# A change to a kernel

A Trainium2 kernel in Tile for eight cores. Each change is traced through the code before it is run; then its result is given, and at the end why.

## The inputs

From the reference program:

~~~python
D_MODEL = 1024
BATCH = 1
SEQ = 512
DEPTH = 1
HEAD_DIM = 64
SSD_HEADS = 16
SSD_D_INNER = SSD_HEADS * HEAD_DIM
SSD_GROUPS = 4
SSD_STATE = 128
SSD_CONV = 4
SSD_CHUNK = 128
CONV_CH = SSD_D_INNER + 2 * SSD_GROUPS * SSD_STATE
ATT_HEADS = 16
ATT_D = ATT_HEADS * HEAD_DIM
DILATED_PATTERNS = ((128, 1), (512, 4), (2048, 16))
MIX_WIDTH = SSD_D_INNER + ATT_D
IN_PROJ_WIDTH = SSD_D_INNER + CONV_CH + SSD_HEADS + 3 * ATT_D
D_FF = 4 * D_MODEL
N_MOD = 6
EPS = 1e-6
kernel_name = 'hybrid_ssd_dilated_attn_block'
_first_inputs = setup_float32
~~~

The reference program's inputs, by name, type and shape, before any split over the cores:

~~~text
x: bfloat16 [1, 512, 1024]
c: bfloat16 [1, 1024]
norm1_w: bfloat16 [1, 1024]
norm2_w: bfloat16 [1, 1024]
w_ada: bfloat16 [1, 1024, 6144]
b_ada: bfloat16 [1, 6144]
w_in: bfloat16 [1, 1024, 6160]
conv_w: bfloat16 [1, 4, 2048]
conv_b: bfloat16 [1, 2048]
dt_bias: bfloat16 [1, 16]
a_log: bfloat16 [1, 16]
d_skip: bfloat16 [1, 16]
ssd_norm_w: bfloat16 [1, 1024]
q_norm_w: bfloat16 [1, 64]
k_norm_w: bfloat16 [1, 64]
attn_norm_w: bfloat16 [1, 1024]
w_out: bfloat16 [1, 2048, 1024]
w_ff1: bfloat16 [1, 1024, 4096]
w_ff2: bfloat16 [1, 4096, 1024]
~~~

## The kernel

This version passes the check below.

~~~python
from concourse import mybir
import concourse.bass as bass
A = mybir.AluOpType
F = mybir.ActivationFunctionType
X = mybir.AxisListType.X
bf = mybir.dt.bfloat16
f32 = mybir.dt.float32
f16 = mybir.dt.float16
i32 = mybir.dt.int32
u16 = mybir.dt.uint16
RG = [list(range(8))]
EPS = 1e-6
NEG = -1.0e30
def input_shard_spec():
    eight = ("core_a", "core_b", "hbm")
    return {
        "ssd_norm_w": (None, eight),
        "attn_norm_w": (None, eight),
        "dt_bias": (None, eight),
        "a_log": (None, eight),
        "d_skip": (None, eight),
        "w_out": (None, None, "hbm"),
        "w_ff1": (None, None, eight),
        "w_ff2": (None, None, "hbm"),
    }
def kernel(tc, ins, outs):
    nc = tc.nc
    V, S, G, T = nc.vector, nc.scalar, nc.gpsimd, nc.tensor
    out = outs[0]
    from contextlib import ExitStack
    es = ExitStack()
    pool = es.enter_context(tc.sbuf_pool(name="sb", bufs=1))
    wk = es.enter_context(tc.sbuf_pool(name="wk", bufs=2))
    ps = es.enter_context(tc.psum_pool(name="ps", bufs=1))
    early = es.enter_context(ExitStack())
    early.enter_context(tc.manual_schedule(engines={mybir.EngineType.PE, mybir.EngineType.DVE, mybir.EngineType.Activation}))
    S.preload_act_table_set("natural_log_exp_and_others")
    def bank(tag, shape=(128, 512), dt=f32, name=None):
        nb = {"big": 3, "tok": 3, "sm": 2}[tag]
        return ps.tile(list(shape), dt, tag=tag, bufs=nb, name=name or tag)
    def after(inst, src):
        tc.add_manual_dep(
            inst.ins, src.ins.name,
            mybir.DependencyInfo(mybir.DependencyClass.Sync, mybir.DependencyReason.DATA),
            reason="hold the load",
        )
    D = nc.sync
    prm = pool.tile([10, 128], bf, name="prm")
    prc = pool.tile([8, 128], bf, name="prc")
    prn = pool.tile([31, 128], bf, name="prn")
    w_ada = ins["w_ada"][0]
    b_ada = ins["b_ada"][0]
    w_in = ins["w_in"][0]
    xin = pool.tile([128, 4, 1024], bf, name="xin", tag="r0")
    def load_x(tb):
        D.dma_start(out=xin[:, tb, :], in_=ins["x"][0, tb * 128 : tb * 128 + 128, :])
    D.dma_start(out=prc[:, :], in_=ins["c"][0].rearrange("(k p) -> k p", p=128))
    for tb in range(4):
        load_x(tb)
    D.dma_start(out=prm[0:8, :], in_=ins["norm1_w"][0].rearrange("(k p) -> k p", p=128))
    pid = D.partition_id()
    c128 = pid * 128
    grp = pid // 2
    wad = pool.tile([128, 8, 256], bf, name="wad", tag="r4")
    D.dma_start(out=wad[:], in_=w_ada[:, bass.ds(pid * 256, 256)].rearrange("(k p) n -> p k n", p=128))
    D.dma_start(out=prm[8:10, :], in_=b_ada[bass.ds(pid * 256, 256)].rearrange("(j n) -> j n", j=2))
    D.dma_start(out=prn[27:31, :], in_=b_ada[bass.ds(pid * 512 + 2048, 512)].rearrange("(j n) -> j n", j=4))
    wch = pool.tile([128, 3, 8, 128], bf, name="wch")
    def load_ch(j, off):
        return D.dma_start(out=wch[:, j, :, :], in_=w_in[:, bass.ds(off, 128)].rearrange("(k p) n -> p k n", p=128))
    wtok = pool.tile([128, 2, 8, 2, 128], bf, name="wtok")
    def load_tok(j, off):
        return D.dma_start(out=wtok[:, j // 2, :, j % 2, :], in_=w_in[:, bass.ds(c128 + off, 128)].rearrange("(k p) n -> p k n", p=128))
    load_tok(0, 3088)
    load_tok(1, 4112)
    cw = ins["conv_w"][0]
    cb_ = ins["conv_b"]
    D.dma_start(out=prn[0:4, :], in_=cw[:, bass.ds(c128, 128)])
    D.dma_start(out=prn[4:8, :], in_=cw[:, bass.ds(grp * 128 + 1024, 128)])
    D.dma_start(out=prn[8:12, :], in_=cw[:, bass.ds(grp * 128 + 1536, 128)])
    D.dma_start(out=prn[12:13, :], in_=cb_[:, bass.ds(c128, 128)])
    D.dma_start(out=prn[13:15, :], in_=cb_[0].rearrange("(s n) -> s n", s=4)[2:4, bass.ds(grp * 128, 128)])
    hpar = pool.tile([128, 3, 2], bf, name="hpar")
    pooled = []
    for o, n_ in ((17, "q_norm_w"), (18, "k_norm_w")):
        pooled.append(G.dma_start(out=prn[o : o + 1, :].rearrange("o (d n) -> o d n", d=2), in_=ins[n_][:, :].unsqueeze(1).to_broadcast([1, 2, 64])))
    pooled.append(G.dma_start(out=prn[15:16, :], in_=ins["ssd_norm_w"][:, :]))
    pooled.append(G.dma_start(out=prn[16:17, :], in_=ins["attn_norm_w"][:, :]))
    pooled.append(G.dma_start(out=prn[19:27, :], in_=ins["norm2_w"][0].rearrange("(k p) -> k p", p=128)))
    for o, n_ in enumerate(("dt_bias", "a_log", "d_skip")):
        pooled.append(G.dma_start(out=hpar[:, o, :], in_=ins[n_][:, :].partition_broadcast(128)))
    held = [load_ch(0, c128 + 1024), load_ch(1, grp * 128 + 2048), load_tok(2, 5136), load_ch(2, grp * 128 + 2560)]
    wdt = pool.tile([128, 8, 2], bf, name="wdt")
    held.append(D.dma_start(out=wdt[:], in_=w_in[:, bass.ds(pid * 2 + 3072, 2)].rearrange("(k p) n -> p k n", p=128)))
    held.append(load_tok(3, 0))
    wae = pool.tile([128, 8, 512], bf, name="wae", tag="r1")
    big = [held[-2], held[-1]]
    for q in range(2):
        big.append(D.dma_start(
            out=wae[:, q * 4 : q * 4 + 4, :],
            in_=w_ada[q * 512 : q * 512 + 512, bass.ds(pid * 512 + 2048, 512)].rearrange("(k p) n -> p k n", p=128),
        ))
    xown = pool.tile([128, 512], bf, name="xown")
    D.dma_start(out=xown[:], in_=ins["x"][0, bass.ds(grp * 128, 128), bass.ds((pid % 2) * 512, 512)])
    wo = [pool.tile([128, 8, 512], bf, name=f"wo{q}") for q in range(2)]
    wov = ins["w_out"][0].rearrange("(k p) n -> p k n", p=128)
    for q in (1, 0):
        for e in range(2):
            big.append(D.dma_start(out=wo[q][:, e * 4 : e * 4 + 4, :], in_=wov[:, q * 8 + e * 4 : q * 8 + e * 4 + 4, :]))
    w1 = pool.tile([128, 8, 512], bf, name="w1")
    w1v = ins["w_ff1"][0].rearrange("(k p) n -> p k n", p=128)
    for e in range(2):
        big.append(D.dma_start(out=w1[:, e * 4 : e * 4 + 4, :], in_=w1v[:, e * 4 : e * 4 + 4, :]))
    w2 = pool.tile([128, 8, 4, 512], bf, name="w2")
    w2v = ins["w_ff2"][0].rearrange("(r j p) n -> p r j n", p=128, j=4)
    for j in range(4):
        for e in range(2):
            big.append(D.dma_start(out=w2[:, e * 4 : e * 4 + 4, j, :], in_=w2v[:, e * 4 : e * 4 + 4, j, :]))
    for a_, b_ in zip(big, big[2:]):
        after(b_, a_)
    idf = pool.tile([128, 128], f32, name="idf")
    G.memset(idf[:], 1.0)
    G.affine_select(out=idf[:], in_=idf[:], pattern=[[-1, 128]], compare_op=A.is_equal, fill=0.0, base=0, channel_multiplier=1)
    idb = pool.tile([128, 128], bf, name="idb")
    V.tensor_copy(idb[:], idf[:])
    idh = pool.tile([128, 128], f16, name="idh")
    V.tensor_copy(idh[:], idf[:])
    eps = pool.tile([128, 1], f32, name="eps")
    V.memset(eps[:], EPS)
    tri = pool.tile([128, 128], f32, name="tri")
    G.memset(tri[:], 1.0)
    G.affine_select(out=tri[:], in_=tri[:], pattern=[[1, 128]], compare_op=A.is_ge, fill=0.0, base=0, channel_multiplier=-1)
    trineg = pool.tile([128, 128], bf, name="trineg")
    trib = pool.tile([128, 128], bf, name="trib")
    V.tensor_copy(trib[:], tri[:])
    V.tensor_scalar(trineg[:], tri[:], -NEG, NEG, op0=A.mult, op1=A.add)
    ssx = pool.tile([128, 4], f32, name="ssx")
    rsx = pool.tile([128, 4], f32, name="rsx")
    xh = pool.tile([128, 4, 1024], f16, name="xh", tag="r2")
    junk = pool.tile([128, 1024], bf, name="junk")
    junk2 = pool.tile([128, 1024], bf, name="junk2", tag="y")
    xT = [bank("tok" if i == 3 else "big", (128, 2, 512), f16, f"xT{i}") for i in range(4)]
    def warm(a_, b_, n_):
        pw = bank("tok", name="pw")
        for i in range(n_):
            T.matmul(pw[:, 0 : b_.shape[1]], a_, b_, start=True, stop=True)
    def x_square(tb):
        if tb != 1:
            S.activation(junk[:], xin[:, tb, :], F.Square, accum_out=ssx[:, tb : tb + 1])
        else:
            V.tensor_tensor_reduce(junk2[:], xin[:, tb, :], xin[:, tb, :], 1.0, 0.0, A.mult, A.add, ssx[:, tb : tb + 1])
    def x_stat(tb):
        S.activation(rsx[:, tb : tb + 1], ssx[:, tb : tb + 1], F.Ln, scale=1.0 / 1024.0, bias=eps[:])
        S.activation(rsx[:, tb : tb + 1], rsx[:, tb : tb + 1], F.Exp, scale=-0.5)
    def x_rest(tb):
        if tb != 2:
            x_stat(tb)
        if tb != 2:
            V.tensor_scalar(xh[:, tb, :], xin[:, tb, :], rsx[:, tb : tb + 1], None, op0=A.mult)
        for k in range(8):
            T.transpose(xT[k // 2][:, k % 2, tb * 128 : tb * 128 + 128], xh[:, tb, k * 128 : k * 128 + 128], idh[:])
    nstream = [0]
    def exchange(dst, src, **kw):
        nstream[0] += 1
        with tc.collective(replica_groups=RG, shared_outs=[dst], sems=1, stream=f"x{nstream[0]}") as cc:
            (recv,) = cc.sems
            inc = cc.remote_dma_broadcast_einops(dst, src, remote_sem=recv, **kw)
            cc.wait_inc(recv, inc, acquire=[dst])
    def allgather(dst, src):
        exchange(dst, src, repeat="R p f -> S p R f")
    def alltoall(dst, src):
        exchange(dst, src, rearrange="R p S f -> S p R f")
    pcp = bank("sm", (128, 64), bf, "pcp")
    T.transpose(pcp[:, 0:8], prc[:, :], idb[0:8, 0:8])
    pa_ = pool.tile([128, 18], f32, name="pa_")
    V.tensor_copy(pa_[:, 0:8], pcp[:, 0:8])
    ce = pool.tile([128, 8], f32, name="ce")
    S.activation(ce[:], pa_[:, 0:8], F.Exp, scale=-1.0)
    V.tensor_scalar(ce[:], ce[:], 1e30, 1.0, op0=A.min, op1=A.add)
    V.reciprocal(ce[:], ce[:])
    ca = pool.tile([128, 8], f16, name="ca")
    V.tensor_tensor(ca[:], ce[:], pa_[:, 0:8], op=A.mult)
    rel = pool.tile([128, 128], i32, name="rel")
    rel_i = G.iota(rel[:], pattern=[[-1, 128]], base=128, channel_multiplier=1)
    for d in pooled:
        after(d, rel_i)
    mi = pool.tile([128, 2, 128], i32, name="mi", tag="tm1")
    V.tensor_scalar(mi[:, 0, :], rel[:], 3, None, op0=A.bitwise_and)
    V.tensor_scalar(mi[:, 1, :], rel[:], 15, None, op0=A.bitwise_and)
    mf = pool.tile([128, 2, 128], f32, name="mf", tag="tm0")
    V.tensor_scalar(mf[:], mi[:], 0.0, None, op0=A.is_equal)
    warm(idb[:], idb[:], 28)
    x_square(0)
    x_square(1)
    x_rest(0)
    x_square(2)
    x_rest(1)
    x_stat(2)
    x_square(3)
    mp = bank("sm", (128, 2), f32, "mp")
    for j in range(2):
        for k in range(8):
            T.matmul(mp[:, j : j + 1], wad[:, k, j * 128 : j * 128 + 128], ca[:, k : k + 1], start=k == 0, stop=k == 7)
    V.tensor_scalar(xh[:, 2, :], xin[:, 2, :], rsx[:, 2:3], None, op0=A.mult)
    T.transpose(pcp[:, 32:42], prm[:, :], idb[0:10, 0:10])
    V.tensor_copy(pa_[:, 8:18], pcp[:, 32:42])
    mo = pool.tile([128, 2], f32, name="mo")
    mo_i = V.tensor_tensor(mo[:], mp[:], pa_[:, 16:18], op=A.add)
    x_rest(2)
    x_rest(3)
    warm(xh[:, 3, 0:128], xh[:, 3, 0:256], 11)
    for d in held:
        after(d, mo_i)
    ma = pool.tile([128, 8, 2], f32, name="ma")
    allgather(ma[:], mo[:])
    mav = ma[:].rearrange("p r j -> p (r j)")
    q0 = pool.tile([128, 512], f16, name="q0")
    q1 = pool.tile([128, 512], f16, name="q1")
    kT = pool.tile([128, 512], f16, name="kT")
    G.memset(q0[64:128, :], 0.0)
    G.memset(q1[0:64, :], 0.0)
    vaug = pool.tile([128, 4, 2, 65], bf, name="vaug")
    G.memset(vaug[:, :, :, 64:65], 1.0)
    u = pool.tile([128, 3, 515], bf, name="u", tag="r5")
    G.memset(u[:, :, 0:3], 0.0)
    pc = pool.tile([128, 31], f32, name="pc")
    diag = pool.tile([128, 12, 128], bf, name="diag", tag="r6")
    wqk = pool.tile([128, 1], f32, name="wqk")
    ncb = pool.tile([128, 3], f32, name="ncb")
    aneg = pool.tile([128, 2], f32, name="aneg")
    dtb = pool.tile([128, 2], f32, name="dtb")
    dsk = pool.tile([128, 2], f32, name="dsk")
    def par_diag(b):
        for i in range(b * 4, b * 4 + 4):
            V.tensor_scalar(diag[:, i, :], idb[:], pc[:, i : i + 1], None, op0=A.mult)
    def par():
        pcq = bank("sm", (128, 64), bf, "pcq")
        T.transpose(pcq[:, 0:31], prn[:, :], idb[0:31, 0:31])
        V.tensor_copy(pc[:], pcq[:, 0:31])
        V.scalar_tensor_tensor(wqk[:], pc[:, 17:18], -0.125, pc[:, 18:19], op0=A.mult, op1=A.mult)
        V.tensor_scalar(ncb[:], pc[:, 12:15], -1.0, None, op0=A.mult)
        S.activation(aneg[:], hpar[:, 1, :], F.Exp)
        V.tensor_scalar(aneg[:], aneg[:], -1.0, None, op0=A.mult)
        V.tensor_copy(dtb[:], hpar[:, 0, :])
        V.tensor_copy(dsk[:], hpar[:, 2, :])
    g1 = pool.tile([128, 8], f32, name="g1")
    V.scalar_tensor_tensor(g1[:], mav[:, 8:16], 1.0, pa_[:, 8:16], op0=A.add, op1=A.mult)
    h1 = pool.tile([128, 8, 512], f16, name="h1", tag="r3")
    for k in (0, 2, 6, 1, 3, 4, 7, 5):
        src = xT[k // 2][:, k % 2, :]
        if k in (2, 3, 7):
            S.activation(h1[:, k, :], src, F.Identity, bias=mav[:, k : k + 1], scale=g1[:, k : k + 1])
        else:
            V.tensor_scalar(h1[:, k, :], src, g1[:, k : k + 1], mav[:, k : k + 1], op0=A.mult, op1=A.add)
    act = pool.tile([128, 3, 512], bf, name="act")
    ses = {}
    def ch_proj(b):
        pu = bank("big", name="pu")
        for k in range(8):
            T.matmul(pu[:], wch[:, b, k, :], h1[:, k, :], start=k == 0, stop=k == 7)
        if b != 1:
            S.copy(u[:, b, 3:515], pu[:])
        else:
            V.tensor_copy(u[:, b, 3:515], pu[:])
    def ch_conv(b):
        pv = bank("big", name="pv")
        for i in range(4):
            T.matmul(pv[:], diag[:, b * 4 + i, :], u[:, b, i : i + 512], start=i == 0, stop=i == 3)
        se = wk.tile([128, 512], f32, name="se", tag="w2k", bufs=3)
        S.activation(se[:], pv[:], F.Exp, bias=ncb[:, b : b + 1], scale=-1.0)
        V.tensor_scalar(se[:], se[:], 1e18, None, op0=A.min)
        ses[b] = (pv, se)
    def ch_silu(b):
        pv, se = ses[b]
        S.activation(se[:], se[:], F.Ln, bias=1.0)
        S.activation(se[:], se[:], F.Exp, scale=-1.0)
        V.scalar_tensor_tensor(act[:, b, :], pv[:], pc[:, 12 + b : 13 + b], se[:], op0=A.add, op1=A.mult)
    relf = pool.tile([128, 128], f32, name="relf")
    V.tensor_copy(relf[:], rel[:])
    cnt = pool.tile([128, 3, 128], f32, name="cnt", tag="yo")
    V.tensor_tensor(cnt[:, 0, :], mf[:, 0, :], mf[:, 1, :], op=A.add)
    V.scalar_tensor_tensor(cnt[:, 1, :], relf[:], 128.0, cnt[:, 0, :], op0=A.is_le, op1=A.add)
    V.tensor_scalar(cnt[:, 2, :], cnt[:, 0, :], 1.0, None, op0=A.add)
    V.scalar_tensor_tensor(cnt[:, 2, :], relf[:], 128.0, cnt[:, 2, :], op0=A.is_ge, op1=A.mult)
    mask = pool.tile([128, 4, 128], f32, name="mask")
    lc = pool.tile([128, 3, 128], f32, name="lc", tag="hst")
    V.tensor_scalar(lc[:], cnt[:], 1.0, None, op0=A.max)
    S.activation(lc[:], lc[:], F.Ln)
    V.tensor_scalar(cnt[:], cnt[:], 0.0, -NEG, op0=A.is_equal, op1=A.mult)
    V.tensor_tensor(mask[:, 1:4, :], cnt[:], lc[:], op=A.subtract)
    V.tensor_copy(mask[:, 0, :], mask[:, 1, :])
    dts = pool.tile([128, 4, 2], f32, name="dts")
    dta = pool.tile([128, 4, 2], f32, name="dta")
    dtt = pool.tile([128, 4, 2], f32, name="dtt")
    dtp = pool.tile([128, 2, 4, 2], bf, name="dtp")
    nacs = pool.tile([128, 4, 2], f32, name="nacs")
    eacs = pool.tile([128, 4, 2], f32, name="eacs")
    last = pool.tile([128, 4, 2], f32, name="last")
    lm = pool.tile([128, 2, 512], f32, name="lm", tag="r4")
    dec = pool.tile([128, 4, 2], f32, name="dec")
    cdec = pool.tile([128, 4, 2], f32, name="cdec")
    def dt_proj():
        ptd = bank("sm", (128, 8), f32, "ptd")
        for tb in range(4):
            for k in range(8):
                T.matmul(ptd[:, tb * 2 : tb * 2 + 2], h1[:, k, tb * 128 : tb * 128 + 128], wdt[:, k, :], start=k == 0, stop=k == 7)
        V.tensor_tensor(dts[:], ptd[:].rearrange("p (t h) -> p t h", h=2), dtb[:].unsqueeze(1).to_broadcast([128, 4, 2]), op=A.add)
        V.tensor_scalar(dtt[:], dts[:], -1.0, None, op0=A.mult)
        V.tensor_tensor(dtt[:], dtt[:], dts[:], op=A.min)
        S.activation(dtt[:], dtt[:], F.Exp)
        S.activation(dtt[:], dtt[:], F.Ln, bias=1.0)
        V.scalar_tensor_tensor(dts[:], dts[:], 0.0, dtt[:], op0=A.max, op1=A.add)
        V.tensor_tensor(dta[:], dts[:], aneg[:].unsqueeze(1).to_broadcast([128, 4, 2]), op=A.mult)
        V.tensor_copy(dtp[:, 0], dta[:])
        V.tensor_tensor(dtp[:, 1], dta[:], dtp[:, 0], op=A.subtract)
    def decay():
        pac = bank("sm", (128, 8), f32, "pac")
        for e in range(2):
            T.matmul(pac[:], trib[:], dtp[:, e].rearrange("p t h -> p (t h)"), start=e == 0, stop=e == 1)
        prs = []
        for h in range(2):
            pr_ = bank("tok", (128, 4, 128), f32, "pr_")
            for c in range(4):
                for e in range(2):
                    T.matmul(pr_[:, c, :], dtp[:, e, c, h : h + 1].to_broadcast([128, 128]), trib[:], start=e == 0, stop=False)
                T.matmul(pr_[:, c, :], idb[:], trineg[:], start=False, stop=True)
            prs.append(pr_)
        V.tensor_scalar(nacs[:].rearrange("p t h -> p (t h)"), pac[:], -1.0, None, op0=A.mult)
        S.activation(eacs[:].rearrange("p t h -> p (t h)"), pac[:], F.Exp)
        for h in range(2):
            V.tensor_copy(last[:, :, h], prs[h][:, :, 127])
            for c in range(4):
                S.activation(lm[:, h, c * 128 : c * 128 + 128], prs[h][:, c, :], F.Exp, bias=nacs[:, c, h : h + 1])
        V.tensor_tensor(dec[:], last[:], nacs[:], op=A.add)
        S.activation(dec[:], dec[:], F.Exp)
        S.activation(cdec[:], last[:], F.Exp)
    zg = pool.tile([128, 4, 128], bf, name="zg")
    ze = pool.tile([128, 4, 128], f32, name="ze", tag="ze")
    zr = pool.tile([128, 4, 128], bf, name="zr")
    rq = pool.tile([128, 2, 8], f32, name="rq")
    qks = {}
    def tok_mm(pt, tb, w, k, first, last):
        T.matmul(pt[:, tb % 2, :], h1[:, k, tb * 128 : tb * 128 + 128], wtok[:, w, k].rearrange("p a b -> p (a b)"), start=first, stop=last)
    def qk_proj():
        pts = [bank("tok", (128, 2, 256), f32, "pt") for g in range(2)]
        ks = (0, 2, 6, 3, 1, 4, 7, 5)
        for e in range(2):
            for k in ks:
                for g in range(2):
                    tok_mm(pts[g], g * 2 + e, 0, k, k == ks[0], k == ks[-1])
        for g in range(2):
            ptv = pts[g][:].rearrange("p e n -> p (e n)")
            sq = wk.tile([128, 8, 64], f32, name="sq", tag="w2k", bufs=3)
            S.activation(sq[:].rearrange("p a b -> p (a b)"), ptv, F.Square, scale=0.125)
            V.tensor_reduce(rq[:, g, :], sq[:], axis=X, op=A.add)
            S.activation(rq[:, g, :], rq[:, g, :], F.Ln, bias=eps[:])
            S.activation(rq[:, g, :], rq[:, g, :], F.Exp, scale=-0.5)
            qk = wk.tile([128, 8, 64], f16, name="qk")
            V.tensor_tensor(
                qk[:], ptv.rearrange("p (a b) -> p a b", a=8),
                rq[:, g, :].unsqueeze(2).to_broadcast([128, 8, 64]), op=A.mult,
            )
            qks[g] = qk
    def qk_tr(g):
        sl = slice(g * 256, g * 256 + 256)
        qkf = qks[g][:].rearrange("p (e w a) b -> p e w (a b)", e=2, w=2)
        ptr = bank("sm", (128, 2, 256), f16, "ptr")
        for w in range(2):
            for e in range(2):
                T.transpose(ptr[:, w, e * 128 : e * 128 + 128], qkf[:, e, w, :], idh[:])
        V.tensor_scalar(kT[:, sl], ptr[:, 1, :], wqk[:], None, op0=A.mult)
        V.tensor_copy(q0[0:64, sl], ptr[0:64, 0, :])
        V.tensor_copy(q1[64:128, sl], ptr[64:128, 0, :])
    def vz_proj(g):
        pt = bank("tok", (128, 2, 256), f32, "pt")
        for tb in (2 * g, 2 * g + 1):
            for k in range(8):
                tok_mm(pt, tb, 1, k, k == 0, k == 7)
        V.tensor_copy(vaug[:, 2 * g : 2 * g + 2, :, 0:64], pt[:, :, 0:128].rearrange("p e (h d) -> p e h d", h=2))
        S.activation(ze[:, 2 * g : 2 * g + 2, :], pt[:, :, 128:256], F.Exp, scale=-1.0)
        S.copy(zr[:, 2 * g : 2 * g + 2, :], pt[:, :, 128:256])
    def z_silu():
        V.tensor_scalar(ze[:], ze[:], 1e18, None, op0=A.min)
        S.activation(ze[:], ze[:], F.Ln, bias=1.0)
        S.activation(ze[:], ze[:], F.Exp, scale=-1.0)
        G.tensor_tensor(zg[:], zr[:], ze[:], op=A.mult)
    ob = pool.tile([128, 4, 128], bf, name="ob")
    send_a = pool.tile([128, 8, 130], u16, name="send_a")
    ssa = pool.tile([128, 4], f32, name="ssa")
    nmx = pool.tile([128, 8], f32, name="nmx")
    rden = pool.tile([128, 4, 2], f32, name="rden")
    at = {}
    def att_a(i):
        qb, h = i // 2, i % 2
        W = (qb + 1) * 128
        sp = bank("tok", name="sp")
        T.matmul(sp[:, 0:W], (q0, q1)[h][:, qb * 128 : qb * 128 + 128], kT[:, 0:W], start=True, stop=True)
        sm = wk.tile([128, 512], f32, name="smk", tag="w2k", bufs=3)
        V.tensor_tensor_reduce(
            sm[:, 0:W], sp[:, 0:W], mask[:, 3 - qb :, :].rearrange("p a b -> p (a b)"),
            1.0, 3.0e38, A.add, A.min, nmx[:, i : i + 1],
        )
        pr = wk.tile([128, 512], bf, name="pr", bufs=3)
        S.activation(pr[:, 0:W], sm[:, 0:W], F.Exp, bias=nmx[:, i : i + 1], scale=-1.0)
        at[i] = pr
    def att_c(i):
        qb = i // 2
        pr = at[i]
        pT = bank("big", (128, 4, 128), bf, "pT")
        for kb in range(qb + 1):
            T.transpose(pT[:, kb, :], pr[:, kb * 128 : kb * 128 + 128], idb[:])
        pTs = wk.tile([128, 4, 128], bf, name="pTs", bufs=3)
        V.tensor_copy(pTs[:, 0 : qb + 1, :], pT[:, 0 : qb + 1, :])
        at[i] = pTs
    def att_d(i):
        qb, h = i // 2, i % 2
        if h == 0:
            at["po"] = bank("sm", (128, 2, 65), f32, "po")
        po = at["po"]
        for kb in range(qb + 1):
            T.matmul(po[:, h, :], at[i][:, kb, :], vaug[:, kb, h, :], start=kb == 0, stop=kb == qb)
        if h == 1:
            V.reciprocal(rden[:, qb, :], po[:, :, 64])
            V.tensor_tensor(
                ob[:, qb, :].rearrange("p (h d) -> p h d", h=2), po[:, :, 0:64],
                rden[:, qb, :].unsqueeze(2).to_broadcast([128, 2, 64]), op=A.mult,
            )
            S.activation(junk[:, 0:128], ob[:, qb, :], F.Square, accum_out=ssa[:, qb : qb + 1])
    def att_step(t):
        if t < 8:
            att_a(t)
        if 1 <= t < 9:
            att_c(t - 1)
        if 2 <= t:
            att_d(t - 2)
    def pack(send, tok, ss, wcol, name):
        for d in range(2):
            G.tensor_copy(send[:].rearrange("p (t d) f -> p t d f", d=2)[:, :, d, 128:130].bitcast(f32), ss[:].unsqueeze(2))
        yT = bank("big", (128, 4, 128), bf, name)
        for tb in range(4):
            T.transpose(yT[:, tb, :], tok[:, tb, :], idb[:])
        sv = send[:].rearrange("p (t d) f -> p t d f", d=2)
        V.tensor_scalar(sv[:, :, 0, 0:128].bitcast(bf), yT[:], wcol, None, op0=A.mult)
        S.activation(sv[:, :, 1, 0:128].bitcast(bf), yT[:], F.Copy, scale=wcol)
    recv_a = pool.tile([128, 8, 130], u16, name="recv_a")
    recv_s = pool.tile([128, 8, 130], u16, name="recv_s")
    xst = pool.tile([128, 4, 2, 64], bf, name="xst")
    xsb = pool.tile([128, 4, 2, 64], bf, name="xsb")
    xdt = pool.tile([128, 4, 2, 64], bf, name="xdt")
    xdd = pool.tile([128, 4, 2, 64], bf, name="xdd")
    Bt = pool.tile([128, 3, 128], bf, name="Bt")
    M = pool.tile([128, 2, 4, 128], bf, name="M", tag="M")
    hst = pool.tile([128, 3, 128], f32, name="hst", tag="hst")
    hsb = pool.tile([128, 3, 128], bf, name="hsb")
    y = pool.tile([128, 4, 2, 64], f32, name="y", tag="y")
    yo = pool.tile([128, 3, 2, 64], f32, name="yo", tag="yo")
    yb = pool.tile([128, 4, 128], bf, name="yb")
    sss = pool.tile([128, 4], f32, name="sss")
    send_s = pool.tile([128, 8, 130], u16, name="send_s")
    def ssd_x():
        pxs = bank("big", (128, 4, 128), bf, "pxs")
        for c in range(4):
            T.transpose(pxs[:, c, :], act[:, 0, c * 128 : c * 128 + 128], idb[:])
        V.tensor_copy(xsb[:], pxs[:].rearrange("p c (h d) -> p c h d", h=2))
        V.tensor_tensor(xdt[:], xsb[:], dts[:].unsqueeze(3).to_broadcast([128, 4, 2, 64]), op=A.mult)
        G.tensor_tensor(xdd[:, 0:3], xdt[:, 0:3], dec[:, 0:3].unsqueeze(3).to_broadcast([128, 3, 2, 64]), op=A.mult)
        for h in range(2):
            G.tensor_scalar(xst[:, :, h, :], xsb[:, :, h, :], dsk[:, h : h + 1], None, op0=A.mult)
    def ssd_b():
        pB = bank("big", (128, 3, 128), bf, "pB")
        for c in range(3):
            T.transpose(pB[:, c, :], act[:, 1, c * 128 : c * 128 + 128], idb[:])
        V.tensor_copy(Bt[:], pB[:])
    def ssd_m():
        pcb = bank("big", (128, 4, 128), f32, "pcb")
        for c in range(4):
            T.matmul(pcb[:, c, :], act[:, 1, c * 128 : c * 128 + 128], act[:, 2, c * 128 : c * 128 + 128], start=True, stop=True)
        for h in range(2):
            V.tensor_tensor(M[:, h], pcb[:], lm[:, h, :].rearrange("p (c l) -> p c l", c=4), op=A.mult)
    def ssd_h():
        pst = bank("big", (128, 3, 128), f32, "pst")
        for c in range(3):
            T.matmul(pst[:, c, :], Bt[:, c, :], xdd[:, c].rearrange("p h d -> p (h d)"), start=True, stop=True)
        V.tensor_copy(hst[:, 0, :], pst[:, 0, :])
        for c in (1, 2):
            for h in range(2):
                hs = slice(h * 64, h * 64 + 64)
                V.scalar_tensor_tensor(hst[:, c, hs], hst[:, c - 1, hs], cdec[:, c, h : h + 1], pst[:, c, hs], op0=A.mult, op1=A.add)
        G.tensor_copy(hsb[:], hst[:])
    pys = []
    def ssd_d():
        pyd = bank("big", (128, 4, 128), f32, "pyd")
        for c in range(4):
            T.matmul(pyd[:, c, :], idb[:], xst[:, c].rearrange("p h d -> p (h d)"), start=True, stop=False)
            for h in range(2):
                T.matmul(pyd[:, c, h * 64 : h * 64 + 64], M[:, h, c, :], xdt[:, c, h, :], start=False, stop=h == 1)
        pys.append(pyd)
    def ssd_o():
        pyo = bank("big", (128, 3, 128), f32, "pyo")
        for c in range(3):
            T.matmul(pyo[:, c, :], act[:, 2, (c + 1) * 128 : (c + 2) * 128], hsb[:, c, :], start=True, stop=True)
        V.tensor_tensor(yo[:], pyo[:].rearrange("p c (h d) -> p c h d", h=2), eacs[:, 1:4].unsqueeze(3).to_broadcast([128, 3, 2, 64]), op=A.mult)
        V.tensor_tensor(y[:, 1:4], pys[0][:, 1:4, :].rearrange("p c (h d) -> p c h d", h=2), yo[:], op=A.add)
    def ssd_y():
        V.tensor_tensor(yb[:, 0, :], pys[0][:, 0, :], zg[:, 0, :], op=A.mult)
        V.tensor_tensor(yb[:, 1:4, :], y[:, 1:4].rearrange("p c h d -> p c (h d)"), zg[:, 1:4, :], op=A.mult)
        for c in range(4):
            jk = junk[:, 128 * (c + 1) : 128 * (c + 2)]
            if c % 2:
                S.activation(jk, yb[:, c, :], F.Square, accum_out=sss[:, c : c + 1])
            else:
                V.tensor_tensor_reduce(jk, yb[:, c, :], yb[:, c, :], 1.0, 0.0, A.mult, A.add, sss[:, c : c + 1])
        pack(send_s, yb, sss, pc[:, 15:16], "yT")
        alltoall(recv_s[:], send_s[:])
    mb = pool.tile([128, 8, 4], f32, name="mb")
    mbv = mb[:].rearrange("p r j -> p (r j)")
    def mods():
        mp2 = bank("sm", (128, 4), f32, "mp2")
        for j in range(4):
            for k in range(8):
                T.matmul(mp2[:, j : j + 1], wae[:, k, j * 128 : j * 128 + 128], ca[:, k : k + 1], start=k == 0, stop=k == 7)
        mo2 = pool.tile([128, 4], f32, name="mo2")
        V.tensor_tensor(mo2[:], mp2[:], pc[:, 27:31], op=A.add)
        allgather(mb[:], mo2[:])
    qk_proj()
    par()
    early.close()
    for b in range(3):
        par_diag(b)
    qk_tr(0)
    ch_proj(0)
    qk_tr(1)
    att_step(0)
    dt_proj()
    ch_proj(1)
    ch_conv(0)
    att_step(1)
    decay()
    vz_proj(0)
    ch_silu(0)
    att_step(2)
    ch_proj(2)
    ssd_x()
    ch_conv(1)
    att_step(3)
    ch_silu(1)
    ch_conv(2)
    mods()
    att_step(4)
    vz_proj(1)
    ch_silu(2)
    ssd_b()
    att_step(5)
    ssd_m()
    ssd_h()
    att_step(6)
    z_silu()
    ssd_d()
    ssd_o()
    att_step(7)
    ssd_y()
    att_step(8)
    att_step(9)
    pack(send_a, ob, ssa, pc[:, 16:17], "oT")
    alltoall(recv_a[:], send_a[:])
    vpid = nc.vector.partition_id()
    half = vpid % 2
    g2a = pool.tile([128, 8], f32, name="g2a")
    V.scalar_tensor_tensor(g2a[:], mbv[:, 16:24], 1.0, pc[:, 19:27], op0=A.add, op1=A.mult)
    g2 = pool.tile([128, 4], f32, name="g2")
    V.tensor_copy(g2[:], g2a[:, bass.ds(half * 4, 4)])
    mh = pool.tile([128, 2, 4], f16, name="mh")
    V.tensor_copy(mh[:, 0, :], mbv[:, bass.ds(half * 4, 4)])
    V.tensor_copy(mh[:, 1, :], mbv[:, bass.ds(half * 4 + 24, 4)])
    sh2 = pool.tile([128, 8], f16, name="sh2")
    V.tensor_copy(sh2[:], mbv[:, 8:16])
    gbc = pool.tile([128, 2, 512], f32, name="gbc")
    for j in range(2):
        pg = bank("tok", (128, 4, 128), f32, "pg")
        for q in range(4):
            T.matmul(pg[:, q, :], mh[:, j, q : q + 1].to_broadcast([128, 128]), idh[:], start=True, stop=True)
        S.copy(gbc[:, j, :], pg[:].rearrange("p a b -> p (a b)"))
    late = es.enter_context(ExitStack())
    late.enter_context(tc.manual_schedule(engines={mybir.EngineType.PE, mybir.EngineType.DVE, mybir.EngineType.Activation}))
    def bcast(dst, vec, name):
        n_ = vec.shape[1]
        hl = pool.tile([128, 2, n_], bf, name=name)
        V.tensor_copy(hl[:, 0, :], vec)
        V.tensor_tensor(hl[:, 1, :], vec, hl[:, 0, :], op=A.subtract)
        for g in range(n_):
            for e in range(2):
                T.matmul(dst[:, g, :], hl[:, e, g : g + 1].to_broadcast([128, 128]), idb[:], start=e == 0, stop=e == 1)
    rs = pool.tile([128, 4], f32, name="rs")
    V.tensor_reduce(rs[:], recv_s[:, :, 128:130].bitcast(f32).rearrange("p (g d) o -> p g (d o)", d=2), axis=X, op=A.add)
    S.activation(rs[:], rs[:], F.Ln, scale=1.0 / 256.0, bias=eps[:])
    S.activation(rs[:], rs[:], F.Exp, scale=-0.5)
    warm(idb[:], mask[:, 1:3, :].rearrange("p a b -> p (a b)").bitcast(bf), 3)
    prb = bank("tok", (128, 4, 128), f32, "prb")
    bcast(prb, rs[:], "rsp")
    yn = pool.tile([128, 8, 128], bf, name="yn")
    pb = bank("big", name="pb")
    for g in range(4):
        V.tensor_tensor(yn[:, 2 * g : 2 * g + 2, :], recv_s[:, 2 * g : 2 * g + 2, 0:128].bitcast(bf), prb[:, g, :].unsqueeze(1).to_broadcast([128, 2, 128]), op=A.mult)
        for r in (2 * g, 2 * g + 1):
            T.matmul(pb[:], yn[:, r, :], wo[0][:, r, :], start=r == 0, stop=r == 7)
    ra = pool.tile([128, 1], f32, name="ra")
    V.tensor_reduce(ra[:], recv_a[:, :, 128:130].bitcast(f32).rearrange("p r o -> p (r o)"), axis=X, op=A.add)
    S.activation(ra[:], ra[:], F.Ln, scale=1.0 / 1024.0, bias=eps[:])
    S.activation(ra[:], ra[:], F.Exp, scale=-0.5)
    ga = pool.tile([128, 512], f32, name="ga", tag="M")
    V.tensor_scalar(ga[:], gbc[:, 0, :], ra[:], None, op0=A.mult)
    xn1 = pool.tile([128, 512], f32, name="xn1", tag="ze")
    V.tensor_tensor(xn1[:], pb[:], gbc[:, 0, :], op=A.mult)
    V.tensor_tensor(xn1[:], xn1[:], xown[:], op=A.add)
    pas = [bank("big", (128, 256), f32, f"pa{n}") for n in range(2)]
    for n in range(2):
        for r in range(8):
            T.matmul(pas[n][:], recv_a[:, r, 0:128].bitcast(bf), wo[1][:, r, n * 256 : n * 256 + 256], start=r == 0, stop=r == 7)
    xn = pool.tile([128, 512], f32, name="xn")
    xb = pool.tile([128, 512], bf, name="xb")
    xs2 = pool.tile([128, 2], f32, name="xs2")
    send_x = [pool.tile([128, 256 + 2 * n], u16, name=f"send_x{n}") for n in range(2)]
    recv_x = [pool.tile([128, 8, 256 + 2 * n], u16, name=f"recv_x{n}", tag=("r0", "r2")[n]) for n in range(2)]
    tms = [pool.tile([128, 256], f32, name=f"tm{n}", tag=f"tm{n}") for n in range(2)]
    for n in range(2):
        nsl = slice(n * 256, n * 256 + 256)
        V.tensor_tensor(tms[n][:], pas[n][:], ga[:, nsl], op=A.mult)
        V.tensor_tensor(xb[:, nsl], tms[n][:], xn1[:, nsl], op=A.add)
        px = bank("tok", (128, 2, 128), bf, "px")
        for q in range(2):
            T.transpose(px[:, q, :], xb[:, n * 256 + q * 128 : n * 256 + q * 128 + 128], idb[:])
        S.activation(junk[:, nsl], xb[:, nsl], F.Square, accum_out=xs2[:, n : n + 1])
        V.tensor_tensor(
            send_x[n][:, 0:256].bitcast(bf).rearrange("p (q t) -> p q t", q=2), px[:],
            g2[:, 2 * n : 2 * n + 2].unsqueeze(2).to_broadcast([128, 2, 128]), op=A.mult,
        )
        if n == 1:
            V.tensor_tensor(send_x[1][:, 256:258].bitcast(f32), xs2[:, 0:1], xs2[:, 1:2], op=A.add)
        allgather(recv_x[n][:], send_x[n][:])
    pbb = bank("tok", name="pbb")
    for k in range(8):
        T.matmul(pbb[:], sh2[:, k : k + 1].to_broadcast([128, 128]), w1[:, k, :], start=k == 0, stop=k == 7)
    bB = pool.tile([128, 512], f16, name="bB")
    S.copy(bB[:], pbb[:])
    for n in range(2):
        nsl = slice(n * 256, n * 256 + 256)
        G.tensor_tensor(xn[:, nsl], tms[n][:], xn1[:, nsl], op=A.add)
    xg = [recv_x[n][:, :, 0:256].bitcast(bf).rearrange("p (t d) (q c) -> p d q t c", d=2, q=2) for n in range(2)]
    recv_h = [pool.tile([128, 8, 128], bf, name=f"recv_h{j}", tag=f"r{3 + j}") for j in range(4)]
    send_h = [pool.tile([128, 4, 2, 128], bf, name=f"send_h{j}") for j in range(4)]
    def ff_bias(j):
        T.matmul(pfs[j][:], bB[:, j * 128 : j * 128 + 128], dgr[:].rearrange("p t c -> p (t c)"), start=False, stop=True)
    pfs = [bank("tok" if j == 3 else "big", name="pf") for j in range(4)]
    for n in range(2):
        if n == 1:
            r2 = pool.tile([128, 4], f32, name="rr2")
            V.tensor_reduce(r2[:], recv_x[1][:, :, 256:258].bitcast(f32).rearrange("p (t d) o -> p t (d o)", d=2), axis=X, op=A.add)
            S.activation(r2[:], r2[:], F.Ln, scale=1.0 / 1024.0, bias=eps[:])
            ri = pool.tile([128, 4], f32, name="ri")
            S.activation(ri[:], r2[:], F.Exp, scale=0.5)
            rsq = pool.tile([128, 4], f32, name="rsq")
            S.activation(rsq[:], r2[:], F.Exp, scale=-1.0)
            dgr = pool.tile([128, 4, 128], f16, name="dgr")
            for t in range(4):
                V.tensor_scalar(dgr[:, t, :], idh[:], ri[:, t : t + 1], None, op0=A.mult)
            rown = pool.tile([128, 1], f32, name="rown")
            V.tensor_copy(rown[:], rsq[:, bass.ds(vpid // 2, 1)])
            gr = pool.tile([128, 512], f32, name="gr", tag="y")
            V.tensor_scalar(gr[:], gbc[:, 1, :], rown[:], None, op0=A.mult)
        for j in range(4):
            for m, (d, q) in enumerate(((0, 0), (0, 1), (1, 0), (1, 1))):
                k = d * 4 + n * 2 + q
                T.matmul(pfs[j][:], w1[:, k, j * 128 : j * 128 + 128], xg[n][:, d, q], start=n == 0 and m == 0, stop=False)
            if n == 1:
                ff_bias(j)
    def ff_out(j):
        V.tensor_copy(send_h[j][:, :, 1, :], send_h[j][:, :, 0, :])
        alltoall(recv_h[j][:], send_h[j][:].rearrange("p t d c -> p (t d) c"))
    for j in range(4):
        rl = wk.tile([128, 512], f32, name="rl", tag="w2k", bufs=3)
        rlv = rl[:].rearrange("p (t c) -> p t c", t=4)
        if j % 2 == 0:
            S.activation(rl[:], pfs[j][:], F.Relu)
            V.tensor_tensor(send_h[j][:, :, 0, :], rlv, rlv, op=A.mult)
        else:
            V.tensor_scalar(rl[:], pfs[j][:], 0.0, None, op0=A.max)
            S.activation(send_h[j][:, :, 0, :], rlv, F.Square)
        ff_out(j)
    cols = ((0, 256), (256, 128), (384, 128))
    pz = [bank(("tok", "tok", "sm")[n], (128, w), f32, f"pz{n}") for n, (o, w) in enumerate(cols)]
    ov = out[0].rearrange("(t p) (h m c) -> p t h m c", p=128, h=2, m=2)
    allp = [pool.tile([128, 8, 256], bf, name=f"allp{m}", tag=("r1", "r0")[m]) for m in range(2)]
    first = []
    for n, (o, w) in enumerate(cols):
        for j in range(4):
            for r in range(8):
                T.matmul(pz[n][:], recv_h[j][:, r, :], w2[:, r, j, o : o + w], start=j == 0 and r == 0, stop=j == 3 and r == 7)
        t2 = wk.tile([128, w], f32, name="t2", tag=f"t2{w}")
        V.tensor_tensor(t2[:], pz[n][:], gr[:, o : o + w], op=A.mult)
        part = wk.tile([128, w], bf, name="part", tag=f"part{w}")
        p_i = V.tensor_tensor(part[:], t2[:], xn[:, o : o + w], op=A.add)
        m = o // 256
        allgather(allp[m][:, :, o % 256 : o % 256 + w], part[:])
        if n != 1:
            for h in range(2):
                eng = (nc.sync, nc.scalar)[h]
                d = eng.dma_start(out=ov[:, :, h, m, :], in_=allp[m][:].rearrange("p (t h) c -> p t h c", h=2)[:, :, h, :])
                if n == 0:
                    first.append(d)
    for d in first:
        after(d, p_i)
    es.close()
~~~

## The check

Each version is built for the chip and then run in the instruction-level simulator with its race detector on. The run must end, and the outputs must be finite and agree with the reference within bounds. A version can fail by a data race, a semaphore race, a deadlock, NaN or inf, wrong values, a read of memory that it has not written, or a refusal by the build. The simulator fills memory that was never written with NaN and refuses most reads of bytes that still belong to an earlier tile. Tile gives a tile its slot at its first write; tiles of one tag take their slots in the order in which the code first writes them, while other ready work may be reordered; a deadlock over slots is found when the kernel is built.

## Change 1, to the kernel above

~~~diff
--- before.py
+++ after.py
@@ -36,7 +36,9 @@
     early.enter_context(tc.manual_schedule(engines={mybir.EngineType.PE, mybir.EngineType.DVE, mybir.EngineType.Activation}))
     S.preload_act_table_set("natural_log_exp_and_others")
     def bank(tag, shape=(128, 512), dt=f32, name=None):
-        nb = {"big": 3, "tok": 3, "sm": 2}[tag]
+        name = name or tag
+        tag = "sm" if tag == "sm" else "b"
+        nb = {"b": 6, "sm": 2}[tag]
         return ps.tile(list(shape), dt, tag=tag, bufs=nb, name=name or tag)
     def after(inst, src):
         tc.add_manual_dep(
@@ -275,6 +277,8 @@
         S.activation(se[:], se[:], F.Ln, bias=1.0)
         S.activation(se[:], se[:], F.Exp, scale=-1.0)
         V.scalar_tensor_tensor(act[:, b, :], pv[:], pc[:, 12 + b : 13 + b], se[:], op0=A.add, op1=A.mult)
+    par()
+    par_diag(0)
     relf = pool.tile([128, 128], f32, name="relf")
     V.tensor_copy(relf[:], rel[:])
     cnt = pool.tile([128, 3, 128], f32, name="cnt", tag="yo")
@@ -289,6 +293,8 @@
     V.tensor_scalar(cnt[:], cnt[:], 0.0, -NEG, op0=A.is_equal, op1=A.mult)
     V.tensor_tensor(mask[:, 1:4, :], cnt[:], lc[:], op=A.subtract)
     V.tensor_copy(mask[:, 0, :], mask[:, 1, :])
+    par_diag(1)
+    par_diag(2)
     dts = pool.tile([128, 4, 2], f32, name="dts")
     dta = pool.tile([128, 4, 2], f32, name="dta")
     dtt = pool.tile([128, 4, 2], f32, name="dtt")
@@ -523,10 +529,7 @@
         V.tensor_tensor(mo2[:], mp2[:], pc[:, 27:31], op=A.add)
         allgather(mb[:], mo2[:])
     qk_proj()
-    par()
     early.close()
-    for b in range(3):
-        par_diag(b)
     qk_tr(0)
     ch_proj(0)
     qk_tr(1)
~~~

### Trace

1. The hunks in order.
 - `bank`: `big` (3) and `tok` (3) become one PSUM tag `b` with 6 slots. `sm` keeps 2. `name` is now taken from the old tag before the tag is rewritten.
 - After `ch_silu`: `par()` and `par_diag(0)` are added. They touch `pcq` (tag `sm`), `pc`, `wqk`, `ncb`, `aneg`, `dtb`, `dsk`, `diag`.
 - After the mask: `par_diag(1)` and `par_diag(2)`.
 - The tail: `par()` and the `par_diag` loop are removed from around `early.close()`.

2. PSUM space. 6 + 2 = 8 slots, and the largest shapes are one bank: `(128, 512)` f32 and xT `(2, 512)` f16 are both 2048 bytes per partition. The Trainium skill gives 8 banks of 2 KiB, so the total fits exactly, as 3 + 3 + 2 did. All callers pass `big`, `tok` or `sm`, and each keeps its own name.

3. Can the early section lock on tag `b`? First writes: `warm` writes pw (1), `x_rest(0)` writes xT0 to xT3 (2–5), the second `warm` writes pw (6). All six slots are then filled. `qk_proj` needs 7 and 8. Tile 7 can take the first pw's slot, whose matmuls are over. Tile 8 takes the second pw's slot, or under strict rotation xT0's, free after `h1` k=0 and k=1. Those h1 writes are DVE instructions preceding everything PE does in `qk_proj`, and they need only `mav`, `g1` and xT. No cycle arises.

4. Middle trips, tag `b` in code order: pu0 (9), sp0 (10), pu1 (11), pv0 (12), sp1 (13), pT0 (14), two `pr_` (15, 16), pt (17). pv0 stays live until `ch_silu(0)`, which is coded before tile 18 (sp2). Even a rotation of six needs pv0's bank only at 18. Then pT1 (19), pu2 (20), pxs (21), pv1 (22), sp3 (23), pT2 (24), after which `ch_silu(1)` ends pv1. pv2 (25) spans sp4, pT3 and pt (26–28), and `ch_silu(2)` ends it before pB (29). No more than four are live at once.

5. The SSD part: 30 and 31 are sp5 and pT4, pcb (32), pst (33), 34 and 35 attention, pyd (36), pyo (37), sp7 (38), pT6 (39). The two `yb` lines end pyd before yT (40). Tile 42, oT, is the first that rotation would place on pyd's slot, and it is later in the code than that read. Program order is therefore a valid order throughout.

6. The last trips: pg (43, 44), pw (45), prb (46), pb (47), pa0 and pa1 (48, 49), two px (50, 51), pbb (52), four pf (53–56), pz0 and pz1 (57, 58). At pf, four banks are held together; pb, pas and px were consumed by `xn1`, `tms` and `send_x`, and pbb by `S.copy(bB[:], pbb[:])`. pz0 follows the relu reads. Four live plus two spare closes it.

7. Could shared banks corrupt accumulation? A `first_mm` clears its whole bank on the quadrants written, per the Trainium skill's PSUM page. Two live tiles still own different banks, and in `pr_`, `pyd` and `pts` each column group finishes before the next start in its bank. Stale bits from an earlier owner are cleared by the first `start=True`.

8. Does `par()` read something unwritten at its new place? `T.transpose(pcq[:, 0:31], prn[:, :], ...)` needs rows 0–14, 15–18, 19–26 and 27–30; DMAs coded above write all of them. `hpar` rows come from the three `partition_broadcast` loads. `pc`, `wqk`, `ncb`, `aneg`, `dtb`, `dsk` and `diag` are allocated above, and `par` is defined above.

9. Can the earlier position stall PE, DVE or ACT for ever, those queues being manually ordered? The pooled loads are held on `rel_i`, an iota on GpSimd that needs none of the three engines. The SP loads for `prn` precede the loads held on `mo_i`, itself earlier on DVE. The `sm` order stays pcp, mp, pcq; pcp's last read is the `pa_[:, 8:18]` copy and mp's is `mo`, both earlier. PE reaches pcq after its warm matmuls, and DVE copies it after h1. Everything points backwards.

10. `diag` writes now sit on DVE before `qk_proj`: `pc` is written by the copy in `par()`, `idb` long before. Tag `r6` has diag first and `recv_h[3]` later, unchanged. The f32 pointer scalar and bf16 SBUF output are legal, as SBUF to SBUF DVE work.

11. Forecast: no fault was found. The riskiest new access is pts[1]'s first matmul possibly landing on xT0's bank; the h1 lines for k=0 and k=1, before `qk_proj`, close it. A pass is expected, with a slot deadlock the remaining risk.

Verdict before the run: it passes the check (chance of passing: 89 in 100).

### Result

The version passed the check.

## Why change 1 passed

A near version read memory that it had not written, or went out of bounds:

~~~text
concourse.bass_interp.WorkerFailure: Worker process crashed during simulation: 1 (exit code 1), 2 (exit code 1), 3 (exit code 1), 4 (exit code 1), 6 (exit code 1), 7 (exit code 1), 8 (exit code 1)
Worker 1 raised RuntimeError: Attempt to read data for sbuf tensor pc_337 (id: 46) accessed memory that's uninitialized
(The other workers' errors are in this exception's `raised`, and on stderr.)
~~~

From that version to this one:

~~~diff
--- before.py
+++ after.py
@@ -255,6 +255,4 @@
         else:
             V.tensor_scalar(h1[:, k, :], src, g1[:, k : k + 1], mav[:, k : k + 1], op0=A.mult, op1=A.add)
-    par_diag(1)
-    par_diag(2)
     act = pool.tile([128, 3, 512], bf, name="act")
     ses = {}
@@ -296,4 +294,6 @@
     V.tensor_tensor(mask[:, 1:4, :], cnt[:], lc[:], op=A.subtract)
     V.tensor_copy(mask[:, 0, :], mask[:, 1, :])
+    par_diag(1)
+    par_diag(2)
     dts = pool.tile([128, 4, 2], f32, name="dts")
     dta = pool.tile([128, 4, 2], f32, name="dta")
~~~

The place most easily broken is the order between the writer of `pc` and the `par_diag` calls on DVE, which the early section schedules by hand. `pc` is written by `V.tensor_copy(pc[:], pcq[:, 0:31])` inside `par()`, and `par_diag` reads `pc[:, i : i + 1]` as a per-partition scalar. In this version `par()` stands after `ch_silu`, `par_diag(0)` follows it, and `par_diag(1)` and `par_diag(2)` come after the mask lines, so every read of `pc` is coded after its write.

The near version had `par_diag(1)` and `par_diag(2)` directly after the `h1` loop, before `act` is allocated and so before the `par()` call. Its run stopped with an uninitialized read of `pc_337`, which is those eight `tensor_scalar` instructions reading `pc` before any write: the message names the tensor, not the instruction, but the place of the two calls is all that differs between the versions. Tile derives dependencies from accesses in code order: a read coded before the write has no write to wait for.

The merged PSUM tag also holds: 6 + 2 slots fill the eight 2 KiB banks the Trainium skill gives. The message gives the deciding rule; the code shows the order.

On a chip. No chip run of this version is shown, and a pass in the simulator leaves that open.

The trace in hindsight. The forecast was right. Step 8 touches the deciding place but proves only that `prn` and `hpar` are filled and that `pc` is allocated above; step 10 names the copy in `par()` as the writer of `pc`, and that `par()` precedes all three `par_diag` calls is left to the diff's order, listed in step 1.

Step 5 is right at "Tile 42, oT, is the first that rotation would place on pyd's slot". The tile after yT (40) is pT7 (41), from `att_step(8)`, and oT is 42, so the number of oT is right, and 36 + 6 = 42 is right. Its slip is "The two `yb` lines end pyd": only the first `yb` line reads `pys[0]`, and the second reads `y`. That first line still precedes yT, so the step's conclusion stands.

Step 4 is right at "No more than four are live at once": pv0 (12), sp1 (13), pT0 (14) and the two `pr_` (15, 16) are five tiles under one tag in code order, but sp1 and pT0 are consumed inside `att_step(1)`, before `decay()`; three remain live. The bound holds.

The pass settles the doubt over slot deadlock.

To carry over. When calls that read a small parameter tile are moved earlier in a Tile kernel, check that the call that writes the tile is still coded before every one of them.
